# A change to a kernel

A Trainium2 kernel in raw Bass. Each change is traced through the code before it is run; then its result is given, and at the end why.

## The inputs

From the reference program:

~~~python
D_MODEL = 1024
BATCH = 1
SEQ = 256
DEPTH = 1
A_HEADS = 8
A_HEAD_DIM = 128
IDX_HEADS = 8
IDX_DIM = 64
TOPK_MAX = 256
Q_BLOCK = 128
REL_BUCKETS = 32
REL_MAX_DIST = 128
B_HEADS = 8
B_HEAD_DIM = D_MODEL // B_HEADS
B_CHUNK = 64
C_HEADS = 4
C_QK_DIM = 256
C_V_DIM = 512
C_CHUNK = 128
N_GROUPS = 4
EXPERTS_PER_GROUP = 8
N_EXPERTS = N_GROUPS * EXPERTS_PER_GROUP
EXPERT_TOPK = 2
D_EXPERT = 512
EPS = 1e-6
A_WIDTH = A_HEADS * A_HEAD_DIM
B_WIDTH = B_HEADS * B_HEAD_DIM
C_QK_WIDTH = C_HEADS * C_QK_DIM
C_V_WIDTH = C_HEADS * C_V_DIM
IN_SPLITS = (A_WIDTH, A_WIDTH, A_WIDTH, IDX_HEADS * IDX_DIM, IDX_DIM, IDX_HEADS,
             B_WIDTH, B_WIDTH, B_WIDTH, B_WIDTH,
             C_QK_WIDTH, C_QK_WIDTH, C_V_WIDTH, C_V_WIDTH,
             D_MODEL, D_MODEL, D_MODEL)
N_IN = sum(IN_SPLITS)
DEPTH_2 = 2
N_A = DEPTH_2 // 2
N_B = DEPTH_2 - N_A
D_FF = ((8 * D_MODEL // 3 + 127) // 128) * 128
FFN_RES_SCALE = 0.5
D_A = 2 * D_MODEL
CHUNK = 128
SGU_GROUPS = 8
def setup_inputs(seed=0):
    out = dict(first_inputs(seed))
    for name, value in second_inputs(seed + 1).items():
        if name != "x":
            out[name + "_2"] = value
    return out
def setup_inputs(seed=0):
    import zlib
    import numpy as np
    out = dict(_drawn_inputs(seed))
    spreads = {}
    factors = {'norm2_g': 2.765,
     'hgrn_norm_g': 4.145,
     'router_group_b': 64.0,
     'router_expert_b': 8.0,
     'ffn_norm_2': 3.866,
     'mix_norm_2': 3.916,
     'a_ln_g_2': 33.074,
     'a_ln_b_2': 32.238,
     'a_b_s_2': 4.81,
     'kv_norm_2': 20.349,
     'final_norm_2': 8.328}
    for name, (base, spread) in spreads.items():
        noise = np.random.default_rng([zlib.crc32(name.encode()), seed]).standard_normal(out[name].shape)
        drawn = base * np.exp(spread * noise) if base else spread * noise
        out[name] = jnp.asarray(drawn.astype(out[name].dtype))
    for name, factor in factors.items():
        out[name] = (out[name] * factor).astype(out[name].dtype)
    return out
~~~

## The kernel

This version passes the check below. Parts that the changes do not touch are left out, as marked.

~~~python
from contextlib import ExitStack
import numpy as np
import concourse.bass as bass
from concourse import mybir
F32 = mybir.dt.float32
F32R = mybir.dt.float32r
U32 = mybir.dt.uint32
I32 = mybir.dt.int32
ALU = mybir.AluOpType
ACT = mybir.ActivationFunctionType
AX = mybir.AxisListType.X
NR = 5
NH = 4
NQ = 8
# ... lines 15 to 22 left out
C_ID, C_ONE, C_J, C_SU, C_SL, C_UI, C_IOTA, C_CM = range(0, 1024, 128)
# ... lines 24 to 28 left out
C_QM, C_RANK = 0, 4
# ... lines 30 to 41 left out
    def wait_ge(self, *key):
        if key not in self.at:
            assert self.dry, key
            return
        s, v = self.at[key]
        if self.past.get(id(s), 0) < v:
            self.past[id(s)] = v
            self.e.wait_ge(s.sem, v)
# ... lines 50 to 65 left out
    def __init__(self, n, slot, prev, dst, src, release=None):
        self.n, self.slot, self.prev, self.dst, self.src, self.release = n, slot, prev, dst, src, release
        self.succ, self.final, self.raw, self.after = None, None, None, None
# ... lines 69 to 75 left out
        self.end, self.name, self.kind = info.get("end", False), info.get("name"), info.get("kind")
        self.width = info.get("width", 512)
        self.after = None
# ... lines 79 to 86 left out
def rv(ap):
    return ap.bitcast(F32R)
def v256(ap):
    return ap.rearrange("p (c n) -> p c n", n=256)
def build(nc, a, out, scr):
    with ExitStack() as ctx:
        base = (nc.sbuf_base + 31) // 32 * 32
        placed = [0]
        def mem(off, n):
            placed[0] += 1
            return nc.alloc_sbuf_tensor_at(f"m{placed[0]}", [128, n], F32, offset=base + 4 * off)[:, :]
        def hl(offh, offl, n):
            return rv(v256(mem(offh, n))), rv(v256(mem(offl, n)))
        bank = [ctx.enter_context(nc.psum_tensor(f"bank{i}", [128, 512], F32)) for i in range(8)]
        signals, at, prefix = {}, {}, [""]
        def then_inc(ins, name, *keys, by=1):
            name = prefix[0] + name
            if name not in signals:
                signals[name] = Signal(ctx.enter_context(nc.semaphore(name)))
            s = signals[name]
            s.n += by
            for k in keys:
                at[k] = (s, s.n)
            ins.then_inc(s.sem, by)
        slots = {("raw", i): mem(2048 * i, 2048) for i in range(NR)}
# ... lines 112 to 114 left out
        VT = mem(22144, 128)
        V2 = mem(22272, 32)
        x = mem(22304, 2048).rearrange("p (t n) -> p t n", t=2)
        small = mem(24352, 512)
        KX = mem(53120, 36)
        for i, o in enumerate((31264, 24864, 45600, 48688)):
            slots["ex", i] = mem(o, 2048)
# ... lines 122 to 133 stand in the diff
            slots["half", i] = mem(1024 * i, 1024)
        ex_first = [("ex", i) for i in (9, 10, 0, 1, 2, 3, 4)]
        ex_raw, ex_split = [("raw", i) for i in range(5)], [("ex", i) for i in (5, 7, 6, 8)]
        def K(c, n=128):
            return KC[:, c:c + n]
# ... lines 139 to 147 left out
        def load(dst, src, slot=None, release=None):
            if slot is None:
                kind, n = "raw", NR
                c = counts.get(kind, 0)
                counts[kind] = c + 1
                slot = (kind, c % n)
# ... lines 154 to 158 left out
        def plan_gemm1(name, W, kc, col0, ncols, width=512):
            G[name] = []
            per = 2048 // width
# ... lines 162 to 172 left out
        def plan_gemm2(name, W, kc, cols, evenodd=False):
            G[name] = []
            for g, c in enumerate(cols):
                for k0 in range(0, kc, 8):
                    ld = load(lambda r: r[:, 0:2048].rearrange("p (k n) -> p k n", n=256),
                              W[k0 * 128:(k0 + 8) * 128, c:c + 256].rearrange("(k p) n -> p k n", p=128))
                    for b in range(2):
                        v = ld.raw.rearrange("p (k n) -> p k n", n=256)
# ... lines 181 to 183 left out
        def plan_ada(g, q, slot=None):
            ld = load(lambda r: r.rearrange("p (k n) -> p k n", n=512),
                      a["ada_w"][0][q * 512:(q + 1) * 512, g * 512:(g + 1) * 512].rearrange("(k p) n -> p k n", p=128), slot)
            G["ada", g, q] = [Piece(plan, ld, ld.raw.rearrange("p (k n) -> p k n", n=512), 2048, ada=(g, q))]
        def plan_branch(name, gcol, W, kc, adas):
            for i in range(4):
                plan_gemm2(f"{name}g{i}", win, 8, [gcol + 256 * i])
                plan_gemm2(f"{name}w{i}", W, kc, [256 * i])
                plan_ada(*adas[i])
        def expert_src(e, s):
# ... lines 194 to 201 stand in the diff
                                       for j in range(4)]
            assert not order
        def plan_overflow():
            for e in range(32):
                for s in range(6):
                    OL[e, s] = load(lambda r: r, expert_src(e, s), ("over", s % 2), ("ovu", e, s))
# ... lines 208 to 255 left out
        ld = load(lambda r: r[:, 0:576].rearrange("p (k n) -> p k n", n=72),
                  win[:, IK:IK + 72].rearrange("(k p) n -> p k n", p=128))
# ... lines 258 to 317 left out
        vp, colp, g2p = tiny(24), tiny(16), tiny(8)
# ... lines 319 to 348 left out
        gs = {"A": mem(37152, 512), "B": mem(44064, 512), "C": mem(43552, 512)}
        obT = hl(24864, 31264, 2048)
        cgs = mem(35872, 512)
        ocT = hl(35360, 39456, 4096)
# ... lines 353 to 356 left out
        rj = mem(36896, 512)
        rF = [v256(mem(o, 1024)) for o in (35360, 44576)]
        rC = mem(51424, 128)
        xs = mem(26912, 2048).rearrange("p (t n) -> p t n", t=2)
# ... lines 361 to 378 stand in the diff
        fgain = tiny(8)
        class Norm:
            def __init__(self, name, gain, src, ready, oT=35360, row=None):
                self.name, self.gain, self.src, self.ready = name, gain, src, ready
                self.sq, self.ss, self.half = tiny(4), tiny(2), tiny(2)
                both = mem(oT, 4096)
                self.T = rv(v256(both[:, 0:2048])), rv(v256(both[:, 2048:4096]))
                self.both = rv(both.rearrange("p (h c n) -> p c h n", h=2, c=8))
# ... lines 387 to 454 left out
        where_is = {}
        def tensor(e, w):
# ... lines 457 to 469 left out
            def full(ins, *key):
                then_inc(ins, f"full{where_is[key]}", ("full", key))
            def quads(o, s, m, first=True, last=True):
                for i in range(0, 128, 32):
                    ins = e.matmul(o[i:i + 32], s[:, i:i + 32], m, start=first, stop=last, skip_group_check=True)
                return ins
# ... lines 476 to 524 left out
            def gemm2_wide(name, N):
                for p in walk(name):
                    w.wait_ge(*skey(p, "L"))
                    b = take("m", name, p.b)
                    for k in range(8):
                        w.wait_ge(N.name, k // 2)
                        H, L = parts(p, 128 * k, 128)
# ... lines 532 to 589 left out
            def first():
                o = {}
                for n, p in enumerate(walk("first")):
                    keys = [(p.name, g) for g in groups(p)]
                    w.wait_ge(*skey(p, "L"))
                    if p.k == 0:
                        for j, key in enumerate(keys):
                            o[key] = take(4 + j if n == 2 else "m", *key)
                    step = 256 * len(keys)
                    for j, key in enumerate(keys):
                        if j and n in (1, 4, 7):
                            shift_rows(1, n // 3 + 1)
                        for b in range(2):
                            for i in range(p.m):
                                k = p.k + i
                                w.wait_ge(*h_ready(k))
                                ins = three(o[key][:, 256 * b:256 * b + 256], parts(p, step * i + 256 * j + 128 * b, 128),
                                            (hT[0][:, k, :], hT[1][:, k, :]), k == 0 and b == 0, k == 7, True)
                    used(ins, p, *(keys if p.end else []))
                    if n in (0, 3, 6):
                        shift_rows(0, n // 3 + 1)
                    if n in (1, 4, 7):
                        shift_columns(n // 3 + 1)
# ... lines 613 to 726 left out
            def retention():
                for h in range(4):
                    A = cA[:, 384 * (h % 2):384 * (h % 2) + 384]
                    def part(z, p, lo, hi):
# ... lines 731 to 759 left out
            def slow_turn(name, src, key, chunks):
                w.wait_ge(*key)
                for c in range(0, chunks, 2):
                    turn_pair((name, c // 2), src, c)
                    yield
                yield
            def warm(n, b=None):
                for _ in range(n):
                    e.matmul(bank[where_is["wo", 0, 1] if b is None else b][:, 0:128], K(C_ID), K(C_ONE), start=True, stop=True)
# ... lines 769 to 786 stand in the diff
                w.wait_ge("rWs")
                b = take("s", "rbias")
                for c in range(8):
                    ins = quads(b[:, 0:36], K(C_ONE), rWs[:, c, :], c == 0, c == 7)
                full(ins, "rbias")
            def x_turn(g, ts=(0, 1)):
                for t in ts:
                    w.wait_ge("x1", t, g)
                    b = take("s", "r", g, t)
                    for c in range(4):
                        o = 512 * g + 128 * c
                        ins = e.transpose(b[:, 128 * c:128 * c + 128], x[:, t, o:o + 128], K(C_ID))
# ... lines 799 to 851 left out
            def route():
                w.wait_ge("SEL")
                b = take(3, "rank")
                quads(b[:, 0:32], rC, GW[:, 0, 0:32])
                quads(b[:, 32:64], rC, GW[:, 1, 0:32], last=False)
                full(quads(b[:, 32:64], K(C_ONE), GW[:, 0, 0:32], first=False), "rank")
                b = take(2, "sum")
# ... lines 859 to 886 stand in the diff
                for i in range(2):
                    c = 2 * (s - 4) + i
                    w.wait_ge("taken", ("et", q))
                    for n in range(2):
                        for j, ld in enumerate(XL["set", q, s]):
                            w.wait_ge(*(("ld", ld.n, i) if (q, s) == (NQ - 1, 5) else ("ld", ld.n)))
                            ins = e.matmul(b[n][32 * j:32 * j + 32, :], eT[q % 2][:, 128 * c + 32 * j:128 * c + 32 * j + 32],
                                           ld.raw[:, 1024 * i + 512 * n:1024 * i + 512 * n + 512], start=c == 0, stop=c == 3,
                                           skip_group_check=True)
                    if (q, s, i) == (NQ - 1, 5, 0):
                        warm(8, 4)
                then_inc(ins, "ex_used", ("exu", q, s), ("full", ("ed", q)))
            def y_turn():
                for cp in range(4):
                    b = take("m", "f0", cp)
                    for i in range(4):
                        c, t = 2 * cp + i // 2, i % 2
                        w.wait_ge("y", NQ - 2, t, c // 4)
                        e.matmul(b[:, 128 * i:128 * i + 128], y[t][:, 128 * c:128 * c + 128], K(C_ID), start=i == 0, stop=False,
                                 skip_group_check=True)
            def y_last(n):
                w.wait_ge("finf", NQ - 1, n)
                for c in range(4 * n, 4 * n + 4):
                    ins = e.matmul(bank[where_is["f0", c // 2]][:, 256 * (c % 2):256 * (c % 2) + 256],
                                   (sg if n else hgx)[:, 128 * (c % 4):128 * (c % 4) + 128], ST(NQ - 1).bitcast(F32),
# ... lines 912 to 914 left out
            def experts():
                for q in range(NQ):
                    if q == NQ - 1:
                        held = dict(holder)
                        when(e, w, overflow)
                        holder.clear()
                        holder.update(held)
                    b = take(q % 2, "eu", q, 0)
# ... lines 923 to 928 stand in the diff
                    if q == 0:
                        slot_gates()
                    up(q, 3, b)
                    w.wait_ge("hg", q)
                    b = take(5, "et", q)
                    for c in range(4):
                        ins = e.transpose(b[:, 128 * c:128 * c + 128], hgx[:, c:512:4], K(C_ID))
                    full(ins, "et", q)
                    if q == NQ - 1:
# ... lines 938 to 958 left out
            def overflow():
# ... lines 960 to 967 left out
                for ex in range(32):
                    for kind in range(2):
                        b = [take(2 * kind + t, "og", ex, kind, t) for t in range(2)]
                        for h in range(2):
                            ld = OL[ex, 2 * kind + h]
                            w.wait_ge("ld", ld.n)
                            for i in range(4):
                                k = 4 * h + i
                                w.wait_ge("taken", ("oX", k))
# ... lines 977 to 979 left out
                            then_inc(ins, "used", ("ovu", ex, 2 * kind + h), *[("full", ("og", ex, kind, t)) for t in range(2)])
# ... lines 981 to 999 left out
            def enter(N, part):
                for t in range(2):
                    w.wait_ge(*N.ready[part][t])
# ... lines 1003 to 1014 left out
            def ffn(n, then=None):
# ... lines 1016 to 1046 left out
                def first():
                    held = {z: list(walk(f"f{n}{z}0")) for z in "gu"}
                    o = {}
                    for part in range(2):
                        for z in "gu":
                            for p in held[z]:
                                w.wait_ge(*skey(p, "L"))
                                if part == 0 and p.b == 0:
                                    o[z] = take((4 if z == "g" else 6) if n else "m", p.name, 0)
                                for k in range(4 * part, 4 * part + 4):
                                    w.wait_ge(N.name, k // 2)
                                    ins = three(o[z][:, 256 * p.b:256 * p.b + 256], parts(p, 128 * k, 128),
                                                (N.T[0][:, k, :], N.T[1][:, k, :]), k == 0 and p.b == 0, k == 7, True)
                                if part:
                                    used(ins, p, *([(p.name, 0)] if p.b else []))
                            if part == 0 and z == "g" and n:
                                enter(N, 1)
                            if part == 0 and z == "u" and n == 0:
                                scatter(NQ - 1)
                    if n:
                        row(N, 5)
# ... lines 1068 to 1099 left out
            def stick_logits(j):
# ... lines 1101 to 1104 left out
                def block(h, u):
                    r = slice(64 * (h % 2), 64 * (h % 2) + 64)
                    c = 256 * ((4 * j + h) // 2) + (0, 128, 128)[u]
                    k_ = kk[r, 256 * j + 128 * (u // 2):256 * j + 128 * (u // 2) + 128]
                    n = 3 * PLACE[h] + u
                    return e.matmul(b[n // 4][:, 128 * (n % 4):128 * (n % 4) + 128], k_, qq[r, c:c + 128], start=True,
                                    stop=True, skip_group_check=True)
                block(2, 1)
                then_inc(block(2, 2), "stick", ("szm", j))
# ... lines 1114 to 1289 left out
        def scalar(e, w):
            ticks = Ticks()
            split = [0]
            def inc(ins, what, *keys):
                then_inc(ins, "act_" + what, *keys)
            def taken(ins, *key, also=()):
                then_inc(ins, f"bank{where_is[key]}_act", ("taken", key), *also)
# ... lines 1297 to 1360 left out
            def turned_high(name, T, cp, gain=None):
# ... lines 1362 to 1365 left out
                else:
                    for q in range(2):
                        inc(e.activation(T[0][:, 2 * cp + q, :], b[:, 256 * q:256 * q + 256], ACT.Copy,
                                         scale=gain(2 * cp + q)), "turn", (name + "H", cp))
# ... lines 1370 to 1509 left out
            def x_scaled():
                w.wait_ge(*skey(G["wo"][-1], "used"))
                for i in range(2):
                    w.wait_ge("rrec")
                    inc(e.activation(xs[:, i, :].rearrange("p (k c) -> p k c", k=8), x[:, i, :].rearrange("p (c k) -> p k c", k=8), ACT.Copy,
                                     scale=ssr[:, i:i + 1]), "xs", ("xs", i))
            def gather(g):
                q0, q1 = parts_of[g]
                n = 128 * (q1 - q0)
                per = 1 if g else 2
                for k in range(8):
                    if k // per % 2 == 0:
# ... lines 1522 to 1528 stand in the diff
                        inc(ins, "xg", ("XG", g, k))
            def hidden_high(q):
                for n in range(2):
                    w.wait_ge("full", ("ed", q))
# ... lines 1533 to 1536 left out
            def experts():
                for q in range(NQ):
                    if q == NQ - 1:
# ... lines 1540 to 1545 left out
                    if q > 1:
                        w.wait_ge("exu", q - 2, 5)
# ... lines 1548 to 1671 left out
            def stick():
# ... lines 1673 to 1690 left out
                for step in range(16):
                    if step == 0:
                        w.wait_ge("kk2")
                        for i in range(2):
                            then_inc(e.dma_start(kk_of[1 - i][i], kk_of[i][i]), "dup_in", ("kkd",), by=16)
# ... lines 1696 to 1719 left out
            then_inc(e.dma_start(KC[:, 0:256], a["consts"][:, 0:256]), "id_in", ("ident",), by=16)
            o = 0
            for ap, n in ((a["ada_b"][0], 48), (a["norm1_g"][0], 8)):
                then_inc(e.dma_start(vv0[o:o + n, :], ap.rearrange("(r n) -> r n", n=128)), "rows_in0", ("rows", 0), by=16)
# ... lines 1724 to 1728 left out
            for ap, n in ((a["norm2_g"][0], 8), (a["ffn_norm_2"].rearrange("a b n -> (a b n)"), 32),
                          (a["mix_norm_2"].rearrange("a n -> (a n)"), 16), (a["kv_norm_2"], 8), (a["hgrn_lb_raw"][0], 8)):
                then_inc(e.dma_start(vv0[o:o + n, :], ap.rearrange("(r n) -> r n", n=128)), "rows_in1", by=16)
                o += n
            then_inc(e.dma_start(vv3[0:8, :], a["a_b_s_2"][0]), "rows_in1", by=16)
            then_inc(e.dma_start(vv3[8:9, :], a["hgrn_norm_g"]), "rows_in1", by=16)
            then_inc(e.dma_start(vv3[9:17, :], a["final_norm_g"].rearrange("(r n) -> r n", n=128)), "rows_in1", ("rows", 1),
                     by=16)
# ... lines 1737 to 1755 left out
            first = [p.j for p in G["first"]]
# ... lines 1757 to 1780 left out
            for p in walk("ik"):
# ... lines 1782 to 1785 left out
                then_inc(e.dma_start(ik[64:128], ik[0:64]), "dup_in", ("ik2",), by=16)
# ... lines 1787 to 1909 left out
            then_inc(e.dma_start(out[0, 128:256, 0:512], y[1][:, 0:512]), "out1", ("out_done", 1), by=16)
        acc_free = {7: ("full", ("ada", 6)), 9: ("full", ("ada", 8)), 5: ("full", ("ada", 4)), 11: ("full", ("ada", 10)),
                    6: ("oaL", 1), 8: ("full", ("co", 3, 1)), 10: ("bs", "B", 3)}
        def vector(e, w):
# ... lines 1914 to 1916 left out
            def inc(ins, what, *keys):
                then_inc(ins, "dve_" + what, *keys)
            def taken(ins, *key, also=()):
                then_inc(ins, f"bank{where_is[key]}_dve", ("taken", key), *also)
# ... lines 1921 to 1965 left out
            def run_ada(g, q):
                for p in walk(("ada", g, q)):
# ... lines 1968 to 1970 left out
                    kind, half = g // 2, g % 2
# ... lines 1972 to 1983 left out
                    else:
                        o = (gt1 if kind == 2 else gt2)[:, 512 * half:512 * half + 512]
                        w.wait_ge("gt_b", kind)
# ... lines 1987 to 1999 left out
            def turned_low(name, T, cp, gain=None):
                b = got(name, cp)
                w.wait_ge(name + "H", cp)
                if gain is None:
                    H, L = [z.rearrange("p c n -> p (c n)")[:, 512 * cp:512 * cp + 512] for z in T]
# ... lines 2005 to 2012 left out
            def split_low(name, T, src):
                for i in range(2):
                    w.wait_ge(name + "H", i)
                    H, L = [z.rearrange("p c n -> p (c n)")[:, 1024 * i:1024 * i + 1024] for z in T]
# ... lines 2017 to 2163 left out
            def branch(name):
                for i in range(4):
# ... lines 2166 to 2187 left out
                    if name == "C" and i == 2:
                        b = got("rbias")
                        taken(e.tensor_tensor(rt["bias"], b[:, 0:36], rB, ALU.add), "rbias")
            def mg_low(j):
                w.wait_ge("mgH", j)
                o = slice(512 * j, 512 * j + 512)
                H, L = [z.rearrange("p c n -> p (c n)")[:, o] for z in mgT]
# ... lines 2195 to 2207 stand in the diff
                per = 1 if g else 2
                for k in range(8):
                    if k // per % 2:
# ... lines 2211 to 2217 stand in the diff
                        inc(ins, "xg", ("XG", g, k))
            def router_weights():
                w.wait_ge("cols", 9)
                then(e.scalar_tensor_tensor(out=g2, in0=cols[:, 24:32], scalar=1.0, in1=VT[:, 56:64], op0=ALU.add,
                                            op1=ALU.mult))
                w.wait_ge("colp", 9)
                inc(e.scalar_tensor_tensor(out=g2p, in0=colp[:, 8:16], scalar=1.0, in1=vp[:, 16:24], op0=ALU.add,
                                           op1=ALU.mult), "router", ("g2p",))
                w.wait_ge("router")
                inc(e.tensor_tensor(rWs, rW, cols[:, 16:24].unsqueeze(2).to_broadcast([128, 8, 36]), ALU.mult), "router",
                    ("rWs",))
                inc(e.tensor_tensor(rWg, rW, g2.unsqueeze(2).to_broadcast([128, 8, 36]), ALU.mult), "router", ("rWg",))
# ... lines 2230 to 2233 left out
            def route():
# ... lines 2235 to 2237 left out
                inc(e.tensor_reduce(ssr, s2, AX, ALU.add), "route", ("rss",))
# ... lines 2239 to 2273 left out
                SEL, GT = [GW[:, :, o:o + 32].rearrange("p t (g e) -> p t g e", g=4) for o in (0, 32)]
                hot = Gh.unsqueeze(3).to_broadcast([128, 2, 4, 8])
                w.wait_ge("Gh")
                for t in range(2):
                    ins = e.scalar_tensor_tensor(out=SEL[:, t], in0=R["rep"][:, t, :].unsqueeze(1).to_broadcast([128, 4, 8]),
                                                 scalar=-2e38, in1=Gh[:, t, :].unsqueeze(2).to_broadcast([128, 4, 8]),
                                                 op0=ALU.is_le, op1=ALU.mult)
                inc(ins, "route", ("SEL",))
                inc(e.tensor_tensor(R["g1"], gl, bc(R["m"], 4), ALU.subtract), "route", ("gexp0",))
                inc(e.tensor_tensor(R["d"], R["ing"], bc(R["m8"][:, :, 0:1].rearrange("p t n -> p (t n)"), 8), ALU.subtract),
                    "route", ("d0",))
                inc(e.tensor_scalar(R["sel"], R["rep"], -2e38, None, ALU.is_le), "route", ("sel",))
# ... lines 2286 to 2293 stand in the diff
                w.wait_ge("cm")
                taken(e.tensor_scalar(R["fl"], R["cm"], 32.5, None, ALU.is_gt), "sum")
                w.wait_ge("taken", ("sum",))
                inc(e.tensor_copy(flag.bitcast(I32), R["fl"]), "route", ("gi",))
# ... lines 2298 to 2300 left out
                w.wait_ge("sel")
                then(e.tensor_tensor(R["E"], R["E"], R["sel"], ALU.mult))
                then(e.tensor_reduce(R["den"], R["E"], AX, ALU.add))
                then(e.tensor_tensor(R["den"], R["den"], R["gs"], ALU.mult))
# ... lines 2305 to 2310 stand in the diff
                                      KX[:, C_QM:C_QM + 4].unsqueeze(1).to_broadcast([128, 8, 4]), ALU.mult), "gw")
                w.wait_ge("taken", ("gw",))
                inc(e.tensor_reduce(gw, R["gm"],
                                    AX, ALU.add), "route", ("gw",))
            def experts():
                w.wait_ge("gt", 11)
                for q in range(NQ):
                    if q == NQ - 1:
# ... lines 2319 to 2354 left out
            def overflow():
                for i in range(2):
                    inc(e.tensor_scalar(oD[:, 128 * i:128 * i + 128], K(C_ID), ssr[:, i:i + 1], None, ALU.mult), "over",
                        ("oD", i))
# ... lines 2359 to 2373 left out
                for t in range(2):
                    for n in range(2):
# ... lines 2376 to 2378 left out
                        w.wait_ge("y", NQ - 3, t, n)
# ... lines 2380 to 2429 left out
            def ffn(n, then_=None, keep=False, enters=None):
# ... lines 2431 to 2458 left out
                def ev_up(c):
# ... lines 2460 to 2472 left out
                    H, L = [z.rearrange("p c n -> p (c n)") for z in fb[2 * (c % 2):2 * (c % 2) + 2]]
# ... lines 2474 to 2563 left out
            def stick():
# ... lines 2565 to 2585 left out
                def out_low(j):
                    b = got("sbo", j)
                    w.wait_ge("osH", j)
                    H, L = [z.rearrange("p c n -> p (c n)")[:, 512 * j:512 * j + 512] for z in osT]
# ... lines 2590 to 2611 left out
            first = [p.j for p in G["first"]]
            def gains(c4):
                b = got("shc", c4)
                o = slice(2 * c4, 2 * c4 + 2)
                both, bias = [z[:, 0:16].rearrange("p (s c) -> p s c", s=2)[:, :, o] for z in (cols, VT)]
# ... lines 2617 to 2630 left out
            def h_low(cp):
                w.wait_ge("hG", cp)
                w.wait_ge("hH", cp)
                H, L = [z.rearrange("p c n -> p (c n)")[:, 512 * cp:512 * cp + 512] for z in hT]
# ... lines 2635 to 2654 left out
            raw = VT[:, 120:128]
# ... lines 2656 to 2727 left out
            def f0_entered(N, part):
# ... lines 2729 to 2732 left out
                for t in range(2):
                    w.wait_ge("y", NQ - 1, t, 1)
# ... lines 2735 to 2804 left out
        def gpsimd(e, w):
            ticks = Ticks()
            def inc(ins, what, *keys):
                then_inc(ins, "pool_" + what, *keys)
# ... lines 2809 to 2880 left out
            def branch(name):
                for i in range(4):
                    def ev_out(p):
# ... lines 2884 to 2886 left out
                        w.wait_ge(*(("mg", "A", 3) if name == "B" else ("mg", "B", 3, 0)))
# ... lines 2888 to 2910 left out
            branch("B")
            branch("C")
            when(e, w, lambda: w.wait_ge("ov_y"))
        def sync(e, w):
            split = [0]
            fetched = set()
            def fetch(ld):
                if ld.prev:
                    w.wait_ge(*(ld.prev.release or skey(ld.prev.final, "L")))
# ... lines 2920 to 2926 stand in the diff
                    q = plan[split[0]]
                    split[0] += 1
                    if q.load.final is q and q.load.succ and q.load.succ.n not in fetched:
                        fetch(q.load.succ)
# ... lines 2931 to 2934 left out
            def first(kind, n):
                return next(ld for ld in loads if ld.slot == (kind, n))
            def branch(name):
                for i in range(4):
                    run(f"{name}g{i}")
                    if name == "C" and i == 3:
# ... lines 2941 to 2945 left out
                        fetch(first("pre", 1))
# ... lines 2947 to 2949 left out
                    if g in (4, 10) and q:
                        kind = g // 2
                        if kind == 2:
                            w.wait_ge(*skey(G["Aw3"][-1], "used"))
                        else:
                            w.wait_ge("full", ("ocT", 7))
                        then_inc(e.dma_start(gt1 if kind == 2 else gt2, a["ada_b"][0][kind * 1024:(kind + 1) * 1024]
# ... lines 2957 to 2966 stand in the diff
                            w.wait_ge("taken", ("cd", 3))
                            fetch(first("ex", 4))
            def router_in():
                for dst, src in ((rW[:, :, 0:4], a["router_group_w"][0].rearrange("(k p) n -> p k n", p=128)),
                                 (rW[:, :, 4:36], a["router_expert_w"][0].rearrange("(k p) n -> p k n", p=128)),
                                 (rB[:, 0:4], a["router_group_b"][0].partition_broadcast(128)),
                                 (rB[:, 4:36], a["router_expert_b"][0].partition_broadcast(128))):
                    then_inc(e.dma_start(dst, src), "router_in", ("router",), by=16)
            def overflow():
                w.wait_ge("exu", NQ - 2, 3)
                for ex in range(32):
                    for s in range(6):
                        fetch(OL[ex, s])
                w.wait_ge("ov_y")
            then_inc(e.dma_start(vv2[0:8, :], a["c"][0].rearrange("(r n) -> r n", n=128)), "c_in", ("c",), by=16)
            then_inc(e.dma_start(x, a["x"][0].rearrange("(t p) n -> p t n", p=128)), "x_in", ("x",), by=16)
            for ld in first_loads:
                fetch(ld)
            then_inc(e.dma_start(KC[:, 256:], a["consts"][:, 256:C_N]), "consts_in", by=16)
            then_inc(e.dma_start(KX, a["consts"][:, C_N:]), "consts_in", ("consts",), by=16)
            for i, src in enumerate((a["ada_b"][0][3072:4096], a["ada_b"][0][4096:5120], a["norm2_g"][0])):
                then_inc(e.dma_start(vp[:, 8 * i:8 * i + 8], src.rearrange("(p k) -> p k", k=8)), "vp_in", ("vp",), by=16)
            run("first")
            w.wait_ge("full", ("shc", 3))
            then_inc(e.dma_start(aB[0:32, :], a["rel_bias"]), "rel_in", by=16)
            then_inc(e.dma_start(aO[0:32, :], a["buckets"]), "rel_in", ("rel_bias",), by=16)
            run("bi", "iq", "ik", "aq")
            w.wait_ge("aU")
            then_inc(e.dma_start(scr.ap().rearrange("(h n) -> h n", h=8), aU[0:8, :]), "scr_out", ("scr",), by=16)
# ... lines 2996 to 3001 left out
            then_inc(e.dma_start(aM.rearrange("p (h n) -> p h n", h=8), skew), "skew_in", ("aM",), by=16)
# ... lines 3003 to 3006 left out
            branch("B")
# ... lines 3008 to 3010 left out
            for i in (0, 2):
                fetch(first("pre", i))
            run("wo")
            for pair in (G["wo"][-4:-2], G["wo"][-2:]):
                i = (pair[0].slot + 1) % NH // 2
                assert [(p.slot + 1) % NH for p in pair] == [2 * i, 2 * i + 1]
                w.wait_ge(*skey(pair[1], "used"))
# ... lines 3018 to 3023 stand in the diff
                        when(e, w, overflow)
                    if (q, s) == (NQ - 1, 5):
                        for ld in XL["set", q, s]:
                            w.wait_ge(*ld.prev.release)
                        for i in range(2):
                            for ld in XL["set", q, s]:
                                o = slice(1024 * i, 1024 * i + 1024)
                                then_inc(e.dma_start(ld.raw[:, o], ld.src[:, o]), f"ld_{'last' if i else ''}{ld.slot[0]}{ld.slot[1]}",
                                         ("ld", ld.n, i), by=16)
                        continue
                    for ld in XL["set", q, s]:
                        if ld.n not in fetched:
                            fetch(ld)
# ... lines 3037 to 3039 left out
            w.wait_ge("exu", NQ - 1, 3)
            then_inc(e.dma_start(fg[0], a["final_norm_g"].partition_broadcast(128)), "fg_in0", ("fg", "xf"), by=16)
            for c in range(12):
# ... lines 3043 to 3046 left out
                if c == 4:
# ... lines 3048 to 3050 left out
                    then_inc(e.dma_start(lng, a["a_ln_g_2"][0].partition_broadcast(128)), "ln_in", by=16)
                    then_inc(e.dma_start(lnb, a["a_ln_b_2"][0].partition_broadcast(128)), "ln_in", ("ln_in",), by=16)
# ... lines 3053 to 3061 left out
            then_inc(e.dma_start(fg[1], a["final_norm_2"].partition_broadcast(128)), "fg_in1", ("fg", "out"), by=16)
# ... lines 3063 to 3068 left out
            then_inc(e.dma_start(out[0, 0:128, :], y[0]), "out0", ("out_done", 0), by=16)
            w.wait_ge("out", 1)
            then_inc(e.dma_start(out[0, 128:256, 512:1024], y[1][:, 512:1024]), "out2", ("out_done", 2), by=16)
# ... lines 3072 to 3078 left out
        block = ctx.enter_context(nc.Block())
# ... lines 3080 to 3128 left out
~~~

## The check

Each version is built for the chip and then run in the instruction-level simulator with its race detector on. The run must end, and the outputs must be finite and agree with the reference within bounds. A version can fail by a data race, a semaphore race, a deadlock, NaN or inf, wrong values, a read of memory that it has not written, or a refusal by the build. The simulator fills memory that was never written with NaN and refuses most reads of bytes that still belong to an earlier tile.

## Change 1, to the kernel above

~~~diff
--- before.py
+++ after.py
@@ -122,12 +122,13 @@
         for i in range(2):
             slots["ex", 9 + i] = mem(53184 + 2048 * i, 2048)
         for i in range(2):
-            slots["over", i] = mem((26912, 35360)[i], 2048)
+            slots["over", i] = mem((26912, 36384)[i], 2048)
         slots["ex", 4] = mem(18432 + C_LV, 2048)
         for i in range(4):
             slots["ex", 5 + i] = mem(10240 + 2048 * i, 2048)
-        for i, o in enumerate((37408, 39456, 41504, 43552, 28960)):
+        for i, o in enumerate((37408, 39456, 41504, 43552, 28960, 35360)):
             slots["pre", i] = mem(o, 2048)
+        slots["pre", 6] = [mem(o, 1024) for o in (34336, 47664)]
         for i in range(8):
             slots["ada", i] = mem(35360 + 2048 * i, 2048)
         for i in range(10):
@@ -194,8 +195,10 @@
             W = a[("expert_w_gate", "expert_w_up", "expert_w_down")[s // 2]][0, e]
             return W.rearrange("(p h k) n -> p h (k n)", p=128, h=2)[:, s % 2, :]
         def plan_experts():
-            order = ex_first + [("pre", i) for i in (4, 1, 0, 2)] + ex_raw[:4] + [("pre", 3)] + ex_raw[4:] + ex_split
-            order += (ex_first + ex_raw + ex_split) * 9 + ex_first + ex_raw + ex_split[:3] + ex_raw + ex_first
+            pre = [("pre", i) for i in range(7)]
+            order = ex_first[:6] + pre[5:7] + ex_first[6:] + [pre[4], pre[1], pre[0], pre[2]] + ex_raw[:2] + pre[3:4]
+            order += ex_raw[2:] + ex_split + (ex_first + ex_raw + ex_split) * 9
+            order += ex_raw + ex_first + ex_split[:1] + ex_raw + ex_first
             for q in range(NQ):
                 for s in range(6):
                     XL["set", q, s] = [load(lambda r: r, expert_src(4 * q + j, s), order.pop(0), ("exu", q, s))
@@ -361,18 +364,24 @@
         Z = mem(51064, 360)
         GW = mem(51760, 128).rearrange("p (t n) -> p t n", t=2)
         rk = mem(51888, 64)
-        Sx = mem(33312, 2048).rearrange("p (t n) -> p t n", t=2)
+        S0 = mem(31008, 256).rearrange("p (q t n) -> p q t n", q=1, t=2)
+        Sr = mem(34336, 1792).rearrange("p (q t n) -> p q t n", q=NQ - 1, t=2)
+        X0 = mem(33312, 1024).rearrange("p (q k n) -> p q k n", q=1, k=8)
+        Xr = mem(36384, 7168).rearrange("p (q k n) -> p q k n", q=NQ - 1, k=8)
+        def Sx(q0, q1):
+            return Sr[:, q0 - 1:q1 - 1] if q0 else S0
+        def XG(q0, q1):
+            return Xr[:, q0 - 1:q1 - 1] if q0 else X0
         def ST(q):
-            return rv(Sx[:, :, 128 * q:128 * q + 128])
-        XG = mem(35360, 8192).rearrange("p (q k n) -> p q k n", q=NQ, k=8)
+            return rv(Sx(q, q + 1)[:, 0])
         parts_of = [(0, 1), (1, 4), (4, 8)]
         part_with = [0, 1, 1, 1, 2, 2, 2, 2]
         sg, hgx = mem(21504, 512), mem(44064, 512)
         eT = [mem(44576, 512), mem(45088, 512)]
         y = [mem(47664, 1024), mem(50736, 1024)]
         fin = [rv(mem(28960 + 512 * i, 512)) for i in range(4)]
-        oX = v256(mem(37408, 2048))
-        osg, ohg, oT = [[mem(39456 + 1024 * i + 512 * t, 512) for t in range(2)] for i in range(3)]
+        oX = v256(mem(38432, 2048))
+        osg, ohg, oT = [[mem(o + 512 * t, 512) for t in range(2)] for o in (40480, 41504, 33312)]
         oD, oG, of = mem(21504, 256), mem(21760, 64), osg[0]
         fg = [mem(42528, 1024), mem(43552, 1024)]
         nD, fj = mem(19456, 256), mem(19712, 1024)
@@ -769,18 +778,18 @@
             def fill(lo, hi):
                 for j in range(lo, hi):
                     e.matmul(bank[4 + j // 4][:, 128 * (j % 4):128 * (j % 4) + 128], K(C_ID), K(C_ONE), start=True, stop=True)
-            def gather(g, banks):
+            def gather(g, banks, ks=range(8)):
                 q0, q1 = parts_of[g]
                 n = 128 * (q1 - q0)
                 per = 1 if g else 2
-                for k in range(8):
+                for k in ks:
                     if k % per == 0:
                         o = take(banks[k // per % len(banks)], "ga", g, k // per)
                     for i in range(2):
                         w.wait_ge("xs", i)
                         w.wait_ge("Sx", g, i)
-                        ins = e.matmul(o[:, k % per * n:k % per * n + n], xs[:, i, 128 * k:128 * k + 128], Sx[:, i, 128 * q0:128 * q1],
-                                       start=i == 0, stop=i == 1)
+                        ins = e.matmul(o[:, k % per * n:k % per * n + n].rearrange("p (q n) -> p q n", n=128),
+                                       xs[:, i, 128 * k:128 * k + 128], Sx(q0, q1)[:, :, i, :], start=i == 0, stop=i == 1)
                     if k % per == per - 1:
                         full(ins, "ga", g, k // per)
             def router_bias():
@@ -859,28 +868,33 @@
                 quads(b[:, 0:32], K(C_ONE), GW[:, 0, 0:32], last=False)
                 full(quads(b[:, 0:32], K(C_ONE), GW[:, 1, 0:32], first=False), "sum")
                 warm(3)
-                gather(0, (4, 5, 6, 7))
+                gather(0, (4, 5, 6, 7), range(4))
             def slot_gates():
                 w.wait_ge("GT")
+                for g in (1, 2):
+                    w.wait_ge("Sx", g, 1)
                 b = take(1, "gw")
                 for q in range(NQ):
                     for i in range(2):
-                        ins = quads(b[:, 4 * q:4 * q + 4], Sx[:, i, 128 * q:128 * q + 128], GW[:, i, 32 + 4 * q:36 + 4 * q],
+                        ins = quads(b[:, 4 * q:4 * q + 4], Sx(q, q + 1)[:, 0, i, :], GW[:, i, 32 + 4 * q:36 + 4 * q],
                                     i == 0, i == 1)
                 full(ins, "gw")
             def slots_turned(q0, q1):
                 for q in range(q0, q1):
                     b = take(4 + q % 2, "ST", q)
                     for i in range(2):
-                        ins = e.transpose(b[:, 128 * i:128 * i + 128], Sx[:, i, 128 * q:128 * q + 128], K(C_ID))
+                        ins = e.transpose(b[:, 128 * i:128 * i + 128], Sx(q, q + 1)[:, 0, i, :], K(C_ID))
                     full(ins, "ST", q)
+            def block(ld, i):
+                part, o = (ld.raw[i // 2], 512 * (i % 2)) if ld.slot == ("pre", 6) else (ld.raw, 512 * i)
+                return part[:, o:o + 512]
             def up(q, s, b):
                 for i in range(4):
                     k = 4 * (s % 2) + i
                     w.wait_ge("XG", part_with[q], k)
                     for j, ld in enumerate(XL["set", q, s]):
                         w.wait_ge("ld", ld.n)
-                        ins = e.matmul(b[32 * j:32 * j + 32, :], XG[:, q, k, 32 * j:32 * j + 32], ld.raw[:, 512 * i:512 * i + 512],
+                        ins = e.matmul(b[32 * j:32 * j + 32, :], XG(q, q + 1)[:, 0, k, 32 * j:32 * j + 32], block(ld, i),
                                        start=k == 0, stop=k == 7, skip_group_check=True)
                 then_inc(ins, "ex_used", ("exu", q, s), ("full", ("eu", q, s // 2)))
             def down(q, s, b):
@@ -923,6 +937,8 @@
                     up(q, 0, b)
                     if q:
                         scatter(q - 1)
+                    else:
+                        gather(0, (4, 5, 6, 7), range(4, 8))
                     up(q, 1, b)
                     b = take(2 + q % 2, "eu", q, 1)
                     up(q, 2, b)
@@ -1522,7 +1538,7 @@
                         continue
                     b = got("ga", g, k // per)
                     z = b[:, k % per * n:k % per * n + n].rearrange("p (q n) -> p q n", n=128)
-                    ins = e.activation(XG[:, q0:q1, k, :], z, ACT.Identity, scale=g2p[:, k:k + 1], bias=colp[:, k:k + 1])
+                    ins = e.activation(XG(q0, q1)[:, :, k, :], z, ACT.Identity, scale=g2p[:, k:k + 1], bias=colp[:, k:k + 1])
                     if k % per == per - 1:
                         taken(ins, "ga", g, k // per, also=[("XG", g, k)])
                     else:
@@ -2195,13 +2211,13 @@
                 inc(e.tensor_tensor(L, mg[:, o], H.bitcast(F32), ALU.subtract), "split", ("mgL", j))
             def slots_of(g):
                 q0, q1 = parts_of[g]
-                n = 4 * (q1 - q0)
-                b = bank[where_is["rank",]]
+                v = rk if g else bank[where_is["rank",]]
                 for t in range(2):
-                    o = rv(Sx[:, t, 128 * q0:128 * q1]).rearrange("p (e r) -> p e r", r=32)
-                    v = b[:, 32 * t + 4 * q0:32 * t + 4 * q1].unsqueeze(2).to_broadcast([128, n, 32])
-                    inc(e.tensor_tensor(o, KX[:, C_RANK:C_RANK + 32].unsqueeze(1).to_broadcast([128, n, 32]), v, ALU.is_equal),
-                        "route", ("Sx", g, t))
+                    o = rv(Sx(q0, q1)[:, :, t, :]).rearrange("p q (e r) -> p q e r", r=32)
+                    ranks = KX[:, C_RANK:C_RANK + 32].unsqueeze(1).unsqueeze(1).to_broadcast([128, q1 - q0, 4, 32])
+                    of_token = v[:, 32 * t + 4 * q0:32 * t + 4 * q1].rearrange("p (q e) -> p q e", e=4).unsqueeze(3)
+                    inc(e.tensor_tensor(o, ranks, of_token.to_broadcast([128, q1 - q0, 4, 32]), ALU.is_equal), "route",
+                        ("Sx", g, t))
             def gather(g):
                 q0, q1 = parts_of[g]
                 n = 128 * (q1 - q0)
@@ -2211,7 +2227,7 @@
                         continue
                     b = got("ga", g, k // per)
                     z = b[:, k % per * n:k % per * n + n].rearrange("p (q n) -> p q n", n=128)
-                    ins = e.tensor_scalar(XG[:, q0:q1, k, :], z, g2p[:, k:k + 1], colp[:, k:k + 1], ALU.mult, ALU.add)
+                    ins = e.tensor_scalar(XG(q0, q1)[:, :, k, :], z, g2p[:, k:k + 1], colp[:, k:k + 1], ALU.mult, ALU.add)
                     if k % per == per - 1:
                         taken(ins, "ga", g, k // per, also=[("XG", g, k)])
                     else:
@@ -2286,8 +2302,6 @@
                 got("rank")
                 slots_of(0)
                 gather(0)
-                slots_of(1)
-                slots_of(2)
                 taken(e.tensor_copy(rk, bank[where_is["rank",]][:, 0:64]), "rank", also=[("rk",)])
                 b = got("sum")
                 inc(e.tensor_reduce(R["cm"], b[:, 0:32], AX, ALU.max), "route", ("cm",))
@@ -2305,6 +2319,10 @@
                 then(e.reciprocal(R["den"], R["den"]))
                 then(e.tensor_tensor(R["wg"], R["E"], bc(R["den"], 8), ALU.mult))
                 inc(e.tensor_tensor(GT, hot, R["wg"].unsqueeze(2).to_broadcast([128, 2, 4, 8]), ALU.mult), "route", ("GT",))
+                w.wait_ge("exu", 0, 1)
+                w.wait_ge("rk")
+                slots_of(1)
+                slots_of(2)
                 b = got("gw")
                 taken(e.tensor_tensor(R["gm"],
                                       b[:, 0:32].rearrange("p (q j) -> p q j", j=4),
@@ -2920,7 +2938,11 @@
                 kind, i = ld.slot
                 if kind == "half" and i % 2 == 0:
                     kind, i = "raw", i // 2
-                then_inc(e.dma_start(ld.dst(ld.raw), ld.src), f"ld_{kind}{i}", ("ld", ld.n), by=16)
+                if ld.slot == ("pre", 6):
+                    for h in range(2):
+                        then_inc(e.dma_start(ld.raw[h], ld.src[:, 1024 * h:1024 * h + 1024]), "ld_pre6", ("ld", ld.n), by=16)
+                else:
+                    then_inc(e.dma_start(ld.dst(ld.raw), ld.src), f"ld_{kind}{i}", ("ld", ld.n), by=16)
                 fetched.add(ld.n)
             def ahead(p):
                 while split[0] < reach(p):
@@ -2957,10 +2979,11 @@
                                              .partition_broadcast(128)), f"gt_in{kind}", ("gt_b", kind), by=16)
                     if name == "B" and i < 2:
                         fetch(first("ex", 9 + i))
+                    if name == "B" and i == 1:
+                        w.wait_ge("full", ("ocT", 7))
+                        router_in()
                     if name == "C":
                         w.wait_ge("full", ("ocT", 7))
-                        if i == 0:
-                            router_in()
                         w.wait_ge(*skey(G["Bw3"][-1], "used"))
                         fetch(first("ex", i))
                         if i == 0:
@@ -3018,6 +3041,8 @@
                 for kind in (5 + i, 7 + i):
                     fetch(first("ex", kind))
             w.wait_ge("full", ("lg", 1))
+            for i in (5, 6, 3):
+                fetch(first("pre", i))
             for q in range(NQ):
                 for s in range(6):
                     if (q, s) == (NQ - 1, 3):
~~~

### Trace

1. Hunks in order.
   - Slots: `over 1` moves to 36384; `pre 5` is new at 35360; `pre 6` is new in two pieces at 34336 and 47664.
   - `plan_experts`: new slot order.
   - `Sx` splits into `S0` (31008) and `Sr` (34336 to 36128), `XG` into `X0` (33312 to 34336) and `Xr` (36384 to 43552). `oX`, `osg`, `ohg`, `oT` move.
   - Tensor: `gather` takes `ks` and a [q, n] view; group 0 is cut at k = 4; `slot_gates` waits for Sx; `block` handles the two-piece slot; `k` 4 to 7 are gathered after `up(0, 0)`.
   - Scalar and vector: indexing changes. `slots_of(1)` and `slots_of(2)` read `rk` and come after GT and `exu 0, 1`.
   - Sync: a double DMA for `pre 6`, `router_in` in branch B at i = 1, and early fetches of pre 5, 6, 3.

2. Does the order list have 192 entries, so that `assert not order` holds? 6+2+1+4+2+1+3+4 = 23; nine cycles of 16 give 167; the tail is 5+7+1+5+7 = 25, in total 192. The first sets are: s0 ex9, ex10, ex0, ex1; s1 ex2, ex3, pre5, pre6; s2 ex4, pre4, pre1, pre0; s3 pre2, raw0, raw1, pre3. The last set, indices 188 to 191, is ex1, ex2, ex3, ex4. None is `pre 6`, so the split DMA on `ld.raw[:, o]` stays legal.

3. `pre 6` signals `("ld", ld.n)` twice on `ld_pre6`. `at[k]` keeps the last value, 32, and both transfers must finish to reach 32. An intermediate fill cannot meet it. `block(ld, i)` gives piece i // 2 and offset 512·(i % 2): i = 0 to 3 cover 2048 columns. This closes.

4. Can the cut gather deadlock? With g = 0, `per` is 2: k 0,1 go to bank 4, k 2,3 to 5, k 4,5 to 6, k 6,7 to 7. `range(4)` fills banks 4 and 5. Vector takes `k // per % 2` odd: k 2,3 then k 6,7. `up(0, 0)` needs only k 0 to 3, and the second gather precedes `up(0, 1)`. Vector waits for bank 7 before it reads "sum", but tensor does not take bank 2 again until after the gather. No cycle appears there. Vector's later wait `exu 0, 1` follows gather(0), so tensor can reach it. `slot_gates` comes after `up(0, 2)` and waits for Sx 1 and 2, which need only `exu 0, 1`. This closes too.

5. Operands of `slots_of`: the output is [128, q, 4, 32], three free dimensions, and so are both inputs. Group 1 uses q = 3, rows 0 to 2 of `Sr`; group 2 uses rows 3 to 6. `rk` is written by the copy keyed `("rk",)`, and `w.wait_ge("rk")` precedes the read. The gather's moving operand is at most 4·128 = 512 columns, within one bank.

6. Are the pre slots dead before `Sr` and `Xr` are written? `Sr` covers pre6's first piece and part of pre5, both of s1; `w.wait_ge("exu", 0, 1)` closes that. `Xr` covers pre5, pre0, pre1 and now pre2 of s3. The printed experts body leaves no place before `up(0, 3)` for tensor's gather(1), and the evacuations wait on its matmuls. The Trainium skill's TensorE page states that matmuls complete in program order, so pre2 has been read by then.

7. The overflow buffers: over 1 36384 to 38432 (XG q 1, 2), oX to 40480 (q 3, 4), osg to 41504 (q 5), ohg to 42528 (q 6), oT 33312 to 34336 (`X0`). XG q 7 at 42528 survives, and tensor enters overflow only at q = 7. `Sr` is not touched. This holds.

8. Early fetches after `("full", ("lg", 1))`: pre5 covers `rF[0]` (35360 to 36384), read by the logits, and `rj` (36896 to 37408). Is the last write to `rj` finished by then? The old pre slots began exactly at 37408. The writer of `rj` is in left-out lines, so this stays open. The earlier occupants of 34336 and 47664 are not shown either.

9. `router_in` now waits for `ocT 7` at B, i = 1. Does tensor need B loads beyond those already fetched ahead? Sync fetches successors in five raw slots, so i = 2 is in flight. The turning's place is left out; no fault is shown.

10. Who reads `Sx` last? `ST(q)` is the in-place turned matrix. `ST(7)` was at 33312 + 896 and 33312 + 1920, that is 34208 to 34336 and 35232 to 35360, all below 35360. Now it is row 6 of `Sr`: 34336 + 6·256 = 35872 to 36128. It is read by `y_last(0)`, `y_last(1)` through `ST(NQ - 1).bitcast(F32)`, and by `scatter(NQ - 1)`.

11. What is written at 35872 during those reads? `Norm.__init__` has `oT=35360` and `both = mem(oT, 4096)`. The high half is 35360 to 37408; pair cp takes 512 columns, so cp = 1 is 35872 to 36384, right over `ST(7)`. The f0 chunks are made by `y_turn` and `y_last(n)`: n = 0 completes chunks 0 to 3, pairs 0 and 1; n = 1 completes 4 to 7. Scalar may write pair 1 once its bank is full, while tensor still has `y_last(1)` reading `ST(7)`. No printed wait orders that write after `y_last(1)`.

12. The scatter is later still. In `ffn`'s `first`, `scatter(NQ - 1)` is issued `if part == 0 and z == "u" and n == 0`, after `w.wait_ge(N.name, k // 2)` for k 0 to 3. Pair 1 of the norm is therefore required to be written before the scatter reads `ST(7)`. With the default address the scatter would multiply by the norm's activations. In the old layout `Sx` ended at exactly 35360, where the default begins. The f0 `Norm(...)` call itself is left out, so whether it passes another `oT` is not shown.

13. Weighing: the counts, banks, bytes of `Xr` and the new wait chain close. The strongest fault is `ST(7)` at 35872 under the norm's default buffer: first an unordered write against tensor's reads in `y_last(1)`, then wrong rows in the scatter. The race would be met first. It depends on the left-out f0 constructor; `rj` under pre5 is a second possible race. The forecast is a data race, held with moderate confidence. If it passes, the riskiest access is pre5 and pre6 under `Sr`, closed by `w.wait_ge("exu", 0, 1)`.

Verdict before the run: it fails with a data race (chance of passing: 42 in 100).

### Result

The version failed with a data race.

~~~text
RaceCondition: Single-core race (core 0)
WRITE(m171_219) without proper synchronization with prior op READ(m145_193) which is PE instruction #5512, but this WRITE is only synchronized with PE instructions through #5509.
Prior Instruction I-10082 :  PE Matmult out=[dt.float32@bank0_set:[[512, 128], [1, 256]]] in=[dt.float32@m145_193_set+1536:[[1792, 128], [1, 256]], dt.float32@m148_196_set+256:[[512, 128], [1, 128]]] start_tensor_calc=False stop_tensor_calc=True tile_size=(128, 128) tile_position=(0, 0) 
Current Instruction I-17367 : ACT Activation wait:S[full2]>=3 out=[dt.float32r@m171_219_set+512:[[4096, 128], [1, 256]]] in=[dt.float32@bank2_set:[[512, 128], [1, 256]], 0, dt.float32@m18_66_set+295:[[512, 128], [1, 1]], 0] func=ActivationFunctionType.Copy  update:S[act_turn]++1
~~~

## Trying a fix

Steps 10 and 11 found it: the read is `y_last(1)` on `m145_193+1536`, row 6 of `Sr`, `ST(7)` at 35872; the write is `m171_219+512`, the norm's pair 1, which waits for `full2>=3` only. `ST(7)` must lie below 35360, since `scatter(NQ - 1)` reads it later still.

~~~diff
--- before.py
+++ after.py
@@ -370,5 +370,8 @@
         Xr = mem(36384, 7168).rearrange("p (q k n) -> p q k n", q=NQ - 1, k=8)
         def Sx(q0, q1):
-            return Sr[:, q0 - 1:q1 - 1] if q0 else S0
+            if q0 == 0:
+                return S0
+            o = 4 if q0 > 3 else -3
+            return Sr[:, q0 - o:q1 - o]
         def XG(q0, q1):
             return Xr[:, q0 - 1:q1 - 1] if q0 else X0
~~~

Group 2 takes rows 0 to 3 of `Sr`, 34336 to exactly 35360; group 1 takes rows 4 to 6. Both stay contiguous and `exu 0, 1` still covers both writes. `ST(7)` becomes 35104 to 35360, outside the norm; q 1 to 3 are scattered long before it. No space or count changes. The risk is a left-out late buffer over 35104 to 35232, which held q = 6 before the change, or another fault hidden behind the first. Chance of passing: 84 in 100.

The patched version passed the check.

The run confirms that the fault is gone and that no hidden one shows; the patched version was not run on a chip. The patch cures the fault by address alone, adds no wait and gives up nothing of the change. "`ST(7)` must lie below 35360" is too strong: free bytes outside 35360 to 39456 would also avoid the norm buffer. That `scatter(NQ - 1)` "reads it later still" is likely only, since its body is left out.

## Why change 1 failed

The rule is the code's own: engines synchronise only through semaphores, says the Trainium skill's architecture page, so an ACT write over a PE operand needs a wait that counts the last read. Filling the bank of c = 3 counts nothing of `y_last(1)`. Before the change no such wait was needed, because `Sx` ended where the norm buffer began. A chip could be harmed by the missing order.

The trace in hindsight. Steps 10 and 11 decided it. Step 8 is false in a detail: "The old pre slots began exactly at 37408"; the old list also had `pre 4` at 28960, and 37408 is only the lowest start of the other four. Step 8 also says that the earlier occupants of 34336 and 47664 are not shown, but the printed slot `ada 6`, at 35360 + 6·2048 = 47648 to 49696, covers the second. Step 4 is false in who evacuates the gather: in `vector` the line `if k // per % 2:` leads to `continue`, so for group 0 vector takes k 0,1 and k 4,5 (banks 4 and 6), and scalar takes k 2,3 and k 6,7. The wait before "sum" is therefore for bank 6, not bank 7; the conclusion that no cycle appears is unchanged, since both banks are filled before tensor takes bank 2 again. The count of 192 loads recounts correctly. The result settles the first doubt of step 12, since the write lands on `ST(7)`, which fits the default address for the f0 norm. The second suspicion, `rj` under `pre 5`, is not a race in the check: the patched version keeps that slot and fetch. Steps 6, 8 and 9 rested partly on left-out lines, and step 9's claim that i = 2 is in flight was a guess.

To carry over. When a buffer is re-laid out in the same region, compute the addresses of the rows that are still to be read (here `ST(NQ - 1)`) and compare them with the default addresses of buffers written by the next phase, such as `oT=35360`. Then check which wait orders that write after the final read.
